# A change to a kernel

A Trainium2 kernel in Tile. Each change is traced through the code before it is run; then its result is given, and at the end why.

## The inputs

From the reference program:

~~~python
D_MODEL = 1024
BATCH = 1
SEQ = 2048
DEPTH = 1
CTX_LEN = 256
GRID_W = 64
CHUNK = 128
ROWS_PER_CHUNK = CHUNK // GRID_W
GM_HEADS = 8
GM_HEAD_DIM = 128
GM_WIDTH = GM_HEADS * GM_HEAD_DIM
SSD_HEADS = 16
SSD_HEAD_DIM = 64
SSD_WIDTH = SSD_HEADS * SSD_HEAD_DIM
SSD_STATE = 128
SSD_GROUPS = 2
SSD_HPG = SSD_HEADS // SSD_GROUPS
SSD_CONV = 5
SSD_CHUNK = 128
CONV_CH = SSD_WIDTH + 2 * SSD_GROUPS * SSD_STATE
SSD_IN_WIDTH = SSD_WIDTH + CONV_CH + 2 * SSD_HEADS
MIX_WIDTH = GM_WIDTH + SSD_WIDTH
IN_WIDTH = 2 * GM_WIDTH + SSD_IN_WIDTH
FFN_HIDDEN = -(-8 * D_MODEL // (3 * 256)) * 256
N_MOD = 6
EPS = 1e-6
kernel_name = "hybrid_gmlp_ssd_dit_block"
_first_inputs = setup_inputs
_narrow_inputs = setup_inputs
~~~

The reference program's inputs, by name, type and shape:

~~~text
x: float32 [1, 2048, 1024]
c: float32 [1, 1024]
ctx: float32 [1, 256, 1024]
c_ctx: float32 [1024]
w_ada: float32 [1, 1024, 6144]
b_ada: float32 [1, 6144]
norm1_w: float32 [1, 1024]
w_in: float32 [1, 1024, 4640]
gm_norm_w: float32 [1, 1024]
gm_ws: float32 [1, 8, 128, 128]
gm_bs: float32 [1, 8, 128]
conv_w: float32 [1, 5, 1536]
conv_b: float32 [1, 1536]
ssd_A_log: float32 [1, 2, 16]
ssd_dt_bias: float32 [1, 2, 16]
ssd_D: float32 [1, 16]
ssd_norm_w: float32 [1, 1024]
w_out: float32 [1, 2048, 1024]
norm2_w: float32 [1, 1024]
ffn_w13: float32 [1, 1024, 5632]
ffn_w2: float32 [1, 2816, 1024]
final_norm_w: float32 [1024]
~~~

## The kernel

This version passes the check below. Parts that the changes do not touch are left out, as marked.

~~~python
from contextlib import ExitStack
import concourse.bass as bass
import concourse.tile as tile
from concourse import bass_utils, mybir
from concourse._compat import with_exitstack
F32 = mybir.dt.float32
F32R = mybir.dt.float32r
I32 = mybir.dt.int32
AF = mybir.ActivationFunctionType
ALU = mybir.AluOpType
PSUM = bass.MemoryType.PSUM
P = 128
D = 1024
KT = D // P
SEQ = 2048
CTX = 256
NCH = SEQ // P
NCC = CTX // P
TB = 512
BLK = 1024
NH = 16
HD = 64
# ... lines 23 to 29 stand in the diff
NREC = 2
NX = 8
PRE = 3
NWP = 6
SIDE = 2.74
ADA0 = 4
NSK = 2
MOD1 = (1, 0, 1, 1, 0, 1, 1, 1)
XBC_ORDER = (8, 10, 9, 11, 0, 1, 2, 3, 4, 5, 6, 7)
HID = 2816
NJ = HID // P
EPS = 1e-6
GELU_C = 0.7978845608028654
GELU_A = 0.044715
U_XBC = 0
U_U = U_XBC + 12
U_V = U_U + 8
U_Z = U_V + 8
U_O = U_Z + 8
U_F = U_O + 16
N_UNITS = U_F + 3 * NJ
V_BADA = 0
V_N1 = 48
V_N2 = 56
V_FN = 64
V_SN = 72
V_GN = 80
V_CB = 88
V_CW = 100
V_N = V_CW + 60
C_LE = 0
C_GT = 128
C_GE = 256
C_LT = 384
C_ID = 512
C_N = 640
R_X = 0
R_B = 512
R_C = 640
R_WF = 768
R_WB = 896
R_N = 1024
@with_exitstack
def kernel_body(ctx: ExitStack, tc: tile.TileContext, xT, ctxp, cc, crow, wad1, wad2, vecs, rows,
                             gmb, wall, wdt, gmw, csts, outT, dbg=None):
    nc = tc.nc
# ... lines 76 to 89 stand in the diff
        return tpa.tile([P, 520], F32, name="tma", tag="tma")
    tmp = tma
    def xin():
        return xi.tile([P, 520], F32, name="xin", tag="xin")
    def sml():
        return sp.tile([P, 64], F32, name="sml", tag="sml")
    def mmp():
        return psm.tile([P, TB], F32, name="mmp", tag="mmp")
    def smp():
        return pss.tile([P, TB], F32, name="smp", tag="smp")
    def actt():
        return ap_.tile([P, 2, TB], F32R, name="actt", tag="actt")
    def bc(ap, n):
        return ap.broadcast_to(list(ap.shape[:-1]) + [n])
    rec = [[tc.dram_tile([4 if i < 4 else 2, P, R_N], F32, name=f"rec{i}{g}") for g in range(2)] for i in range(5)]
    fscr = [tc.dram_tile([1, 4 * 32 * P], F32, name=f"fscr{i}") for i in range(4)]
    hscr = [tc.dram_tile([P, D], F32, name=f"hscr{i}") for i in range(NCH)]
    zscr = [tc.dram_tile([P, D], F32, name=f"zscr{i}") for i in range(NCH)]
    mscr = [tc.dram_tile([P, SEQ], F32, name=f"mscr{i}") for i in range(8)]
    gmscr = [tc.dram_tile([P, SEQ], F32, name=f"gmscr{i}") for i in range(8)]
    sscr = [tc.dram_tile([D, TB], F32, name=f"sscr{i}") for i in range(4)]
    rscr = [tc.dram_tile([1, TB], F32, name=f"rscr{i}") for i in range(4)]
# ... lines 112 to 117 stand in the diff
    vec = keep.tile([P, V_N], F32, name="vec")
    ident = keep.tile([P, P], F32, name="ident")
    ones = keep.tile([P, P], F32, name="ones")
    V.memset(ones, 1.0)
    eps_t = keep.tile([P, 1], F32, name="eps_t")
    V.memset(eps_t, EPS)
    m_sb = keep.tile([P, 48, 2], F32, name="m_sb")
    a1 = keep.tile([P, KT, 2], F32, name="a1")
    a2 = keep.tile([P, KT], F32, name="a2")
    sc_t = keep.tile([P, KT, 2], F32, name="sc_t")
    S.activation(sc_t, cc_sb, AF.Tanh, scale=0.5)
    V.scalar_tensor_tensor(out=sc_t, in0=sc_t, scalar=1.0, in1=cc_sb, op0=ALU.add, op1=ALU.mult)
    def ada_load(n):
        for _ in range(n):
            w = actt().bitcast(F32).rearrange("p a b -> p (a b)")
            DMA.dma_start(w, wad1[len(ada_w)])
            ada_w.append(w)
    def ada_mm(nb, rs):
        pr = mmp()
        for k in range(KT):
            PE.matmul(pr[0:2, :], lhsT=sc_t[:, k, :], rhs=ada_w[nb * 4 + k // 2][:, (k % 2) * TB:(k % 2 + 1) * TB], start=(k == 0), stop=(k == KT - 1))
        r = tmp()
        V.tensor_scalar(out=r[0:2, :TB], in0=pr[0:2, :], scalar1=0.5, scalar2=None, op0=ALU.mult)
        rs.append(r)
    def ada_fin(rs):
        pt = smp()
        for i in range(16):
            PE.transpose(out=pt[:, 2 * i:2 * i + 2], in_=rs[i // 4][0:2, (i % 4) * P:(i % 4 + 1) * P], identity=ident[0:2, 0:2])
        V.tensor_tensor(out=m_sb[:, 0:16, :], in0=pt[:, :32].rearrange("p (a b) -> p a b", b=2),
                        in1=bc(vec[:, V_BADA:V_BADA + 16].rearrange("p (a o) -> p a o", o=1), 2), op=ALU.add)
    def ada_rest(mk):
        sb = []
        for i in range(2):
# ... lines 151 to 154 left out
            sb.append(r)
        mr = keep.tile([P, 32, 2], F32, name="mr")
        for i in range(32):
# ... lines 158 to 162 left out
            yield
        V.tensor_tensor(out=m_sb[:, 16:48, 0], in0=mr[:, :, 0], in1=mr[:, :, 1], op=ALU.add)
        V.tensor_tensor(out=m_sb[:, 16:48, 0], in0=m_sb[:, 16:48, 0], in1=vec[:, V_BADA + 16:V_BADA + 48], op=ALU.add)
        V.scalar_tensor_tensor(out=a2, in0=m_sb[:, 32:40, 0], scalar=1.0, in1=vec[:, V_N2:V_N2 + 8], op0=ALU.add, op1=ALU.mult)
# ... lines 167 to 173 left out
    def unit(u):
        assert order[upos[1]] == u
        upos[1] += 1
        while upos[0] < min(len(order), upos[1] + PRE):
            fifo.append(load_unit(order[upos[0]]))
            upos[0] += 1
        return fifo.pop(0)
    def load_unit(u):
        st = ws.tile([P, D], F32, name="ws", tag="ws")
        DMA.dma_start(st, wall[u])
        hi = wp.tile([P, D], F32R, name="whi", tag="whi")
        lo = wp.tile([P, D], F32R, name="wlo", tag="wlo")
        S.copy(hi, st)
        V.tensor_tensor(out=lo, in0=st, in1=hi.bitcast(F32), op=ALU.subtract)
        return hi, lo
    def mm3(ps, terms, late=False):
        n = len(terms)
        if late:
# ... lines 192 to 201 left out
    def newton(ms, w):
        y = sml()[:, :w]
        yi = y.bitcast(I32)
        a = sml()[:, :w]
        V.tensor_scalar(out=yi, in0=ms.bitcast(I32), scalar1=1, scalar2=None, op0=ALU.arith_shift_right)
        V.tensor_scalar(out=yi, in0=yi, scalar1=-1, scalar2=0x5F3759DF, op0=ALU.mult, op1=ALU.add)
        for _ in range(3):
# ... lines 209 to 212 left out
    def rstd_of(ps, n, mk):
        rb, t = mk(), mk()
        S.activation(rb[:, :n], ps[:, :n], AF.Ln, scale=1.0 / D, bias=eps_t)
        S.activation(rb[:, :n], rb[:, :n], AF.Exp, scale=-0.5)
        V.scalar_tensor_tensor(out=t[:, :n], in0=rb[:, :n], scalar=-0.5 / D, in1=rb[:, :n], op0=ALU.mult, op1=ALU.mult)
        V.scalar_tensor_tensor(out=t[:, :n], in0=ps[:, :n], scalar=EPS * D, in1=t[:, :n], op0=ALU.add, op1=ALU.mult)
        V.scalar_tensor_tensor(out=rb[:, :n], in0=t[:, :n], scalar=1.5, in1=rb[:, :n], op0=ALU.add, op1=ALU.mult)
        return rb
    def sq_acc(acc, x, mk, eng=V):
        sq = mk()
        S.activation(sq[:, :TB], x, AF.Square)
        if acc is None:
            return sq
        eng.tensor_tensor(out=acc[:, :TB], in0=acc[:, :TB], in1=sq[:, :TB], op=ALU.add)
        return acc
    def rstd_store(acc, dst, mk):
        ps = smp()
        PE.matmul(ps, lhsT=ones, rhs=acc[:, :TB], start=True, stop=True)
        rb = rstd_of(ps, TB, mk)
        DMA.dma_start(dst, rb[0:1, :TB])
    def stats_x(tb, mk):
        acc = None
        for k in range(KT):
            t = mk()
            DMA.dma_start(t[:, :TB], xT[k * P:(k + 1) * P, tb * TB:(tb + 1) * TB])
            acc = sq_acc(acc, t[:, :TB], mk)
            yield
        yield
        rstd_store(acc, rscr[tb], mk)
        yield
    def load_rb(src, mk):
        rb = mk()
        DMA.dma_start(rb[:, :TB], src.broadcast_to([P, TB]))
        return rb
    def modulate(xt, rb, dst, eng, a, sh):
        xt, rb = xt[:, :TB], rb[:, :TB]
        hi, lo = dst[:, 0, :], dst[:, 1, :]
        if eng is V:
            V.scalar_tensor_tensor(out=xt, in0=xt, scalar=a, in1=rb, op0=ALU.mult, op1=ALU.mult)
            S.activation(hi, xt, AF.Identity, bias=sh)
            V.scalar_tensor_tensor(out=lo, in0=xt, scalar=sh, in1=hi.bitcast(F32), op0=ALU.add, op1=ALU.subtract)
        else:
            G.tensor_tensor(out=xt, in0=xt, in1=rb, op=ALU.mult)
            S.activation(hi, xt, AF.Identity, scale=a, bias=sh)
            G.tensor_scalar(out=xt, in0=xt, scalar1=a, scalar2=sh, op0=ALU.mult, op1=ALU.add)
            V.tensor_tensor(out=lo, in0=xt, in1=hi.bitcast(F32), op=ALU.subtract)
    def load_h1(tb, rb):
        hs = []
        for k in range(KT):
            t = xin()
            DMA.dma_start(t[:, :TB], xT[k * P:(k + 1) * P, tb * TB:(tb + 1) * TB])
            h = actt()
            modulate(t, rb, h, (G, V)[MOD1[k]], a1[:, k, 0:1], m_sb[:, k, 0:1])
            hs.append(h)
        return hs
    def sum_sq(xs, n, eng=V):
        acc = None
        for x in xs:
            sq = tma()
            S.activation(sq[:, :n], x, AF.Square)
            if acc is not None:
                eng.tensor_tensor(out=acc[:, :n], in0=acc[:, :n], in1=sq[:, :n], op=ALU.add)
            else:
                acc = sq
        ps = smp()
        PE.matmul(ps[:, :n], lhsT=ones, rhs=acc[:, :n], start=True, stop=True)
        return rstd_of(ps, n, tma)
# ... lines 280 to 283 left out
    for k in range(KT):
        t = xin()
        DMA.dma_start(t[:, :TB], xT[k * P:(k + 1) * P, 2 * TB:3 * TB])
        x2s.append(t[:, :TB])
# ... lines 288 to 291 left out
    for i in range(KT // 2):
        t = wp.tile([P, D], F32R, name="wlo", tag="wlo").bitcast(F32)
        DMA.dma_start(t[:, :2 * NX2], ctxp[i])
        xcs.append(t[:, :2 * NX2])
    x3t = [wp.tile([P, D], F32R, name="whi", tag="whi").bitcast(F32) for _ in range(4)]
    x3s = [x3t[k // 2][:, (k % 2) * TB:(k % 2 + 1) * TB] for k in range(KT)]
    def first_units():
        fifo.append(load_unit(order[upos[0]]))
# ... lines 300 to 303 left out
    def scale(xs, rb, n, eng):
        for x in xs:
            eng.tensor_tensor(out=x, in0=x, in1=rb[:, :n], op=ALU.mult)
# ... lines 307 to 317 left out
    V.scalar_tensor_tensor(
        out=a1, in0=m_sb[:, 8:16, :], scalar=1.0,
        in1=bc(vec[:, V_N1:V_N1 + 8].rearrange("p (a o) -> p a o", o=1), 2), op0=ALU.add, op1=ALU.mult)
    cw = cst.tile([P, 12, 6], F32, name="cw")
    V.tensor_scalar(out=cw[:, :, 0:5], in0=vec[:, V_CW:V_CW + 60].rearrange("p (a b) -> p a b", b=5),
                    scalar1=0.5, scalar2=None, op0=ALU.mult)
    V.tensor_scalar(out=cw[:, :, 5], in0=vec[:, V_CB:V_CB + 12], scalar1=0.5, scalar2=None, op0=ALU.mult)
# ... lines 325 to 330 left out
    wd = tma()[:, :(KT + 1) * 32]
    G.memset(wd[:, KT * 32:], 0.0)
# ... lines 333 to 335 left out
    V.tensor_tensor(out=wd2[:, :, 1, :], in0=wd, in1=wd2[:, :, 0, :].bitcast(F32), op=ALU.subtract)
    sel = cst.tile([64, 32], F32, name="sel")
    V.tensor_tensor(out=sel, in0=ident[0:64, 0:32], in1=ident[0:64, 32:64], op=ALU.add)
    negA = cst.tile([P, 32], F32, name="negA")
    S.activation(negA, row[:, 32:64], AF.Exp)
    V.tensor_scalar(out=negA, in0=negA, scalar1=-1.0, scalar2=None, op0=ALU.mult)
# ... lines 342 to 349 left out
    def dt_block(c0, stat):
        nch = sum(n for n, _ in stat) // P
        dfs = []
        for n, xs in stat:
            pd = mmp()
            for k in range(KT):
                for h in range(2):
                    PE.matmul(pd[:, :n], lhsT=wd2f[:, k * 64:k * 64 + P], rhs=xs[k][h], start=(k == 0 and h == 0), stop=(k == KT - 1 and h == 1))
            df = tmp()
            S.copy(df[0:64, :n], pd[0:64, :n])
            dfs.append((df, n))
        yield
        ps = smp()
# ... lines 363 to 368 left out
        r = tma()
        e = tma()
        v3 = lambda t: t[:, :w].rearrange("p (a b) -> p a b", b=32)
        V.tensor_tensor(out=v3(r), in0=v3(ps), in1=row[:, 0:32].rearrange("p (o b) -> p o b", o=1).broadcast_to([P, nch, 32]), op=ALU.add)
        S.activation(e[:, :w], r[:, :w], AF.Abs)
        S.activation(e[:, :w], e[:, :w], AF.Exp, scale=-1.0)
        S.activation(e[:, :w], e[:, :w], AF.Ln, bias=1.0)
        dt = dt_sb[:, c0:c0 + nch, :]
        V.scalar_tensor_tensor(out=dt, in0=v3(r), scalar=0.0, in1=v3(e), op0=ALU.max, op1=ALU.add)
        a = r
        V.tensor_tensor(out=v3(a), in0=dt, in1=negA.rearrange("p (o b) -> p o b", o=1).broadcast_to([P, nch, 32]), op=ALU.mult)
# ... lines 380 to 387 left out
        V.tensor_scalar(out=nacs[:, cs, :], in0=acs[:, cs, 16:32], scalar1=-1.0, scalar2=None, op0=ALU.mult)
        for q in range(2):
# ... lines 390 to 392 left out
            t = tma()
# ... lines 394 to 397 left out
        V.tensor_tensor(out=ddt[:, cs, :], in0=ddt[:, cs, :], in1=dt, op=ALU.mult)
        S.activation(tot[:, cs, :], v3(pt), AF.Exp)
    def conv(raw, ch, n):
        acc = tma()
        S.activation(acc[:, :n], raw[:, 0:n], AF.Identity, scale=cw[:, ch, 0:1], bias=cw[:, ch, 5:6])
        for j in range(1, 5):
            V.scalar_tensor_tensor(out=acc[:, :n], in0=raw[:, j:j + n], scalar=cw[:, ch, j:j + 1], in1=acc[:, :n],
                                   op0=ALU.mult, op1=ALU.add)
        th = tma()
        S.activation(th[:, :n], acc[:, :n], AF.Tanh)
        V.scalar_tensor_tensor(out=acc[:, :n], in0=th[:, :n], scalar=1.0, in1=acc[:, :n], op0=ALU.add, op1=ALU.mult)
        return acc
    def to_tok(o, n, q, ch):
        g, coff = (ch // 4, R_X + (ch % 4) * P) if ch < 8 else (ch - 8, R_B)
        nt = n // P
        ps = smp()
        for c in range(nt):
            PE.transpose(out=ps[:, c * P:(c + 1) * P], in_=o[:, c * P:(c + 1) * P], identity=ident)
        t = tma()
# ... lines 417 to 419 left out
    def xbc(blk, hs, hc, tail):
        tb0 = blk * 2
        bt = {}
        def convs(ch, raws, rc):
            return (conv(rc, ch, 256) if rc is not None else None), [conv(raws[j], ch, TB) for j in range(2)]
        def finish(ch, oc, os):
            if oc is not None:
                to_tok(oc, 256, 4, ch)
                yield
            for j in range(2):
# ... lines 430 to 435 left out
                if ch >= 10:
# ... lines 437 to 443 left out
                    for roff, m in ((R_WF, C_LE), (R_WB, C_GE)):
                        t = tma()
# ... lines 446 to 449 left out
                yield
        def mm_ctx(ch, u, raws, rc):
# ... lines 452 to 455 left out
            S.copy(raws[0][:, 0:2], psc[:, 256:258])
            if ch < 10:
                S.copy(rc[:, 2:258], psc[:, 0:256])
                G.memset(rc[:, 0:2], 0.0)
                G.memset(rc[:, 258:260], 0.0)
        def mm_x(ch, u, raws, j, late=False):
            hi, lo = u
            ps = mmp()
            mm3(ps, [(hi[:, k * P:(k + 1) * P], lo[:, k * P:(k + 1) * P], hs[j][k][:, 0, :], hs[j][k][:, 1, :]) for k in range(KT)], late)
            S.copy(raws[j][:, 2:514], ps)
            if j == 0:
                G.tensor_copy(raws[1][:, 0:2], raws[0][:, 512:514])
                if blk == 1:
                    G.tensor_copy(halo[:, ch, :], raws[0][:, 2:4])
            else:
                G.tensor_copy(raws[0][:, 514:516], raws[1][:, 2:4])
                if blk == 1:
                    G.memset(raws[1][:, 514:516], 0.0)
                else:
                    G.tensor_copy(raws[1][:, 514:516], halo[:, ch, :])
        def bufs(ch):
            return [xin() for _ in range(2)], (tmp() if hc is not None and ch < 10 else None)
        pre = {}
        if hc is not None:
            for ch in XBC_ORDER[:NSK]:
                pre[ch] = (unit(U_XBC + ch),) + bufs(ch)
# ... lines 482 to 484 left out
        s1 = s2 = s3 = None
        for ch in XBC_ORDER:
            if s1 is not None:
                s3, s2 = s2, (s1[0],) + convs(*s1)
            if ch in pre:
                u, raws, rc = pre[ch]
                mm_x(ch, u, raws, 1, True)
                yield
            else:
                u = unit(U_XBC + ch)
                raws, rc = bufs(ch)
                if hc is not None:
                    mm_ctx(ch, u, raws, rc)
                else:
                    G.memset(raws[0][:, 0:2], 0.0)
                for j in range(2):
                    mm_x(ch, u, raws, j)
                    yield
                    if j == 0 and s3 is not None:
                        yield from finish(*s3)
                        s3 = None
            if s3 is not None:
                yield from finish(*s3)
                s3 = None
            s1 = (ch, raws, rc)
        next(tail)
        s1 = (s1[0],) + convs(*s1)
        yield from finish(*s2)
        next(tail, None)
        yield from finish(*s1)
# ... lines 515 to 517 left out
        V.scalar_tensor_tensor(out=s[:, :TB], in0=s[:, :TB], scalar=1.0, in1=ps, op0=ALU.add, op1=ALU.mult)
        S.activation(s[:, :TB], s[:, :TB], AF.Tanh, scale=GELU_C)
        V.scalar_tensor_tensor(out=s[:, :TB], in0=s[:, :TB], scalar=1.0, in1=ps, op0=ALU.add, op1=ALU.mult)
        return s
    def stat_terms(hs, c, us, off):
# ... lines 523 to 525 left out
        for k in range(KT):
            hi, lo = us[k // 2]
            fs = slice((k % 2) * TB, (k % 2 + 1) * TB)
            r.append((hs[j][k][:, 0, cs], hs[j][k][:, 1, cs], hi[:, fs], lo[:, fs]))
        return r
    def proj_u(blk, hs):
        for h0 in range(0, 8, 2):
            us = [unit(U_U + h0), unit(U_U + h0 + 1)]
            for j in range(2):
                ts_ = slice((blk * 2 + j) * TB, (blk * 2 + j + 1) * TB)
                for i, (hi, lo) in enumerate(us):
                    m = tmp()
                    DMA.dma_start(m[:, :TB], mscr[h0 + i][:, ts_])
                    ps = mmp()
                    mm3(ps, [(hi[:, k * P:(k + 1) * P], lo[:, k * P:(k + 1) * P], hs[j][k][:, 0, :], hs[j][k][:, 1, :]) for k in range(KT)])
                    t = gelu2(ps, tmp)
                    V.tensor_tensor(out=t[:, :TB], in0=t[:, :TB], in1=m[:, :TB], op=ALU.mult)
                    DMA.dma_start(gmscr[h0 + i][:, ts_], t[:, :TB])
                    yield
    def proj_v(blk, hs):
        def mixing(hh, j, vh):
            ts_ = slice((blk * 2 + j) * TB, (blk * 2 + j + 1) * TB)
            for h in range(4):
                hd = hh * 4 + h
                gw = sp.tile([P, 2, P], F32, name="gw", tag="gw", bufs=2)
# ... lines 551 to 555 left out
                m = tmp()
# ... lines 557 to 561 left out
        for hh in range(2):
            us = [unit(U_V + hh * 4 + i) for i in range(4)]
            for j in range(2):
                vh = []
                for c in range(4):
                    ps = mmp()
                    mm3(ps, stat_terms(hs, j * 4 + c, us, 0))
                    v = gelu2(ps, xin)
                    sq = tmp()
                    ms = sml()[:, :4]
# ... lines 572 to 577 left out
                    vh.append(v)
                    if c == 1 and prev is not None:
                        mixing(*prev)
                    yield
                prev = (hh, j, vh)
        mixing(*prev)
        yield
    def proj_z(blk, hs):
        for g in range(2):
            us = [unit(U_Z + g * 4 + i) for i in range(4)]
            for c in range(8):
                ps = mmp()
                mm3(ps, stat_terms(hs, c, us, 0))
                t = tmp()
                S.activation(t[:, :TB], ps, AF.Tanh, scale=0.5)
                V.scalar_tensor_tensor(out=t[:, :TB], in0=t[:, :TB], scalar=1.0, in1=ps, op0=ALU.add, op1=ALU.mult)
                DMA.dma_start(zscr[blk * 8 + c][:, g * TB:(g + 1) * TB], t[:, :TB])
                yield
    def state_in(rc, g, ci, d):
        xd = tma()
        o = d * 16 + g * 8
        V.tensor_tensor(out=xd[:, :TB].rearrange("p (a b) -> p a b", b=HD),
                        in0=rc[:, R_X:R_X + TB].rearrange("p (a b) -> p a b", b=HD),
                        in1=bc(ddt[:, ci, o:o + 8].rearrange("p (a o) -> p a o", o=1), HD), op=ALU.mult)
        ps = smp()
        PE.matmul(ps, lhsT=rc[:, R_B:R_B + P], rhs=xd[:, :TB], start=True, stop=True)
        return ps
    def state_step(pool, rc, g, ci, d, h):
        ps = state_in(rc, g, ci, d)
        if h is None:
# ... lines 608 to 611 left out
        t = tma()
        V.tensor_tensor(out=t[:, :TB].rearrange("p (a b) -> p a b", b=HD), in0=h.rearrange("p (a b) -> p a b", b=HD),
                        in1=bc(tot[:, ci, o:o + 8].rearrange("p (a o) -> p a o", o=1), HD), op=ALU.mult)
        V.tensor_tensor(out=h, in0=t[:, :TB], in1=ps, op=ALU.add)
# ... lines 616 to 622 left out
    def ssd_ctx(rp, hp):
        for g in range(2):
            c0, c1 = load_rec(rp, 16, g, False), load_rec(rp, 17, g, False)
            for d, order in ((0, ((16, c0), (17, c1))), (1, ((17, c1), (16, c0)))):
# ... lines 627 to 630 left out
                yield
    def ssd_bwd(rp, hp, chunks):
        for c in chunks:
            for g in range(2):
# ... lines 635 to 638 left out
                yield
# ... lines 640 to 643 left out
    def y_seg(st, c, g):
        rc = st["rc"]
        Gt = []
        for q in range(2):
            h0 = g * 8 + q * 4
            fb, bb = tma()[:, :TB], tma()[:, :TB]
# ... lines 650 to 652 left out
            A = tma()[:, :TB]
            for e in range(4):
                es = slice(e * P, (e + 1) * P)
                h = h0 + e
                S.activation(bb[:, es], bb[:, es], AF.Identity, bias=nacs[:, c, h:h + 1])
# ... lines 658 to 661 left out
            G.tensor_tensor(out=A, in0=A, in1=fb, op=ALU.mult)
            Gt.append(A)
            yield
        st["G"] = Gt
        if c < NCH - 1:
            xd = tma()[:, :TB]
            G.tensor_tensor(out=h3(xd), in0=h3(rc[:, R_X:R_X + TB]), in1=hv(ddt[:, c, g * 8:g * 8 + 8]), op=ALU.mult)
            st["xd"] = xd
        hb = tma()[:, :TB]
        DMA.dma_start(hb, hscr[c][:, g * TB:(g + 1) * TB])
        st["hb"] = hb
        yield
    def y_out(st, c, g, ms):
        rc, Gt, hb = st["rc"], st["G"], st["hb"]
        h = hst[(0, g)]
        py, pf, pb = smp(), smp(), smp()
# ... lines 678 to 682 left out
        ya, yb = tma()[:, :TB], hb
        V.tensor_tensor(out=h3(ya), in0=h3(pf), in1=hv(eac[:, c, g * 8:g * 8 + 8]), op=ALU.mult)
        V.tensor_tensor(out=h3(yb), in0=h3(pb), in1=hv(eac[:, c, 16 + g * 8:16 + g * 8 + 8]), op=ALU.mult)
        yield
        if c < NCH - 1:
            pS = smp()
            PE.matmul(pS, lhsT=rc[:, R_B:R_B + P], rhs=st["xd"], start=True, stop=True)
            G.tensor_tensor(out=h3(h), in0=h3(h), in1=hv(tot[:, c, g * 8:g * 8 + 8]), op=ALU.mult)
            V.tensor_tensor(out=h, in0=h, in1=pS, op=ALU.add)
        V.tensor_tensor(out=ya, in0=ya, in1=yb, op=ALU.add)
        V.tensor_tensor(out=ya, in0=ya, in1=py, op=ALU.add)
        G.tensor_tensor(out=h3(yb), in0=h3(rc[:, R_X:R_X + TB]), in1=hv(row[:, 64 + g * 8:64 + g * 8 + 8]), op=ALU.mult)
        V.tensor_tensor(out=ya, in0=ya, in1=yb, op=ALU.add)
        yield
        zt = tma()[:, :TB]
        DMA.dma_start(zt, zscr[c][:, g * TB:(g + 1) * TB])
        V.tensor_tensor(out=ya, in0=ya, in1=zt, op=ALU.mult)
        S.activation(zt, ya, AF.Square, accum_out=ms[:, g:g + 1])
        yield
        return ya
    def y_norm(ys, ms):
        V.tensor_scalar(out=ms, in0=ms, scalar1=1.0 / TB, scalar2=4 * EPS, op0=ALU.mult, op1=ALU.add)
# ... lines 705 to 707 left out
        yield
    def y_store(ys, c):
        for g in range(2):
# ... lines 711 to 713 left out
            t = tma()[:, :TB]
# ... lines 715 to 717 left out
            yield
    def ssd_y(rp):
        its = [(c, g) for c in range(NCH) for g in range(2)]
        st = {}
        st[0] = y_load(rp, *its[0])
        yield from y_seg(st[0], *its[0])
        st[1] = y_load(rp, *its[1])
        ys, ms, norm, store = [], None, None, None
        for i, (c, g) in enumerate(its):
            if i + 1 < len(its):
                yield from y_seg(st[i + 1], *its[i + 1])
            if norm is not None:
                yield from y_norm(*norm[:2])
                norm, store = None, (norm[0], norm[2])
            if g == 0:
                ys, ms = [], sml()[:, :2]
            y = yield from y_out(st.pop(i), c, g, ms)
            ys.append(y)
            if i + 2 < len(its):
                st[i + 2] = y_load(rp, *its[i + 2])
            if store is not None and g == 0:
                yield from y_store(*store)
                store = None
            if g == 1:
                norm = (ys, ms, c)
        yield from y_norm(*norm[:2])
        yield from y_store(norm[0], norm[2])
    def load_mix(tb, half):
        hj = []
        for k in range(KT):
            t = xin()
            if half == 0:
                DMA.dma_start(t[:, :TB], gmscr[k][:, tb * TB:(tb + 1) * TB])
                sn = 0.5
            else:
                DMA.dma_start(t[:, :TB], sscr[tb][k * P:(k + 1) * P, :])
                sn = vec[:, V_SN + k:V_SN + k + 1]
            a = actt()
            S.activation(a[:, 0, :], t[:, :TB], AF.Copy, scale=sn)
# ... lines 757 to 763 stand in the diff
            us = [unit(U_O + half * 8 + m0), unit(U_O + half * 8 + m0 + 1)]
            for j in range(2):
                ts_ = slice((blk * 2 + j) * TB, (blk * 2 + j + 1) * TB)
                for i, (hi, lo) in enumerate(us):
                    m = m0 + i
                    ps = mmp()
                    mm3(ps, [(hi[:, k * P:(k + 1) * P], lo[:, k * P:(k + 1) * P], hs[j][k][:, 0, :], hs[j][k][:, 1, :]) for k in range(KT)])
                    t = tmp()
                    DMA.dma_start(t[:, :TB], xT[m * P:(m + 1) * P, ts_] if half == 0 else x2scr[m][:, ts_])
                    V.scalar_tensor_tensor(out=t[:, :TB], in0=ps, scalar=m_sb[:, 16 + m, 0:1], in1=t[:, :TB], op0=ALU.mult, op1=ALU.add)
                    DMA.dma_start(x2scr[m][:, ts_], t[:, :TB])
                    if pend is not None:
# ... lines 776 to 786 stand in the diff
        for i in range(total):
            if i == total - lead:
                box.extend(fn())
            if next(gen, 0) is StopIteration:
                break
            yield
        yield from gen
    def run(*gens):
        live = [[g, r, 0.0] for g, r in gens]
        main = live[0]
        done = set()
        while len(done) < len(live):
            for i, l in enumerate(live):
                if i in done:
                    continue
                l[2] += l[1] if main[0] is not None else 1
                while l[2] >= 1:
                    l[2] -= 1
                    try:
                        next(l[0])
                    except StopIteration:
                        done.add(i)
                        break
    def chain(*gens):
        for g in gens:
            yield from g
    cctx = ExitStack()
    cp = cctx.enter_context(tc.tile_pool(name="ctxp", bufs=1))
    hcp = [cp.tile([P, 2, 2, NX2], F32R, name=f"hc{k}") for k in range(KT // 2)]
    hc = [hcp[k // 2][:, k % 2, :, :] for k in range(KT)]
    hs = [[], []]
    def put(x, dst, n, a, sh):
        S.activation(dst[:, 0, n], x, AF.Identity, scale=a, bias=sh)
        G.tensor_scalar(out=x, in0=x, scalar1=a, scalar2=sh, op0=ALU.mult, op1=ALU.add)
        V.tensor_tensor(out=dst[:, 1, n], in0=x, in1=dst[:, 0, n].bitcast(F32), op=ALU.subtract)
    for k in range(KT):
        h = actt()
        put(x2s[k], h, slice(0, TB), a1[:, k, 0:1], m_sb[:, k, 0:1])
        hs[0].append(h)
    for i, t in enumerate(xcs):
        ks = slice(2 * i, 2 * i + 2)
        t3 = t.rearrange("p (a b) -> p a b", a=2)
        for k in range(2):
            V.scalar_tensor_tensor(out=t3[:, k, 0:CTX], in0=t3[:, k, 0:CTX], scalar=a1[:, 2 * i + k, 1:2], in1=rbc[:, 0:CTX], op0=ALU.mult, op1=ALU.mult)
            V.tensor_scalar(out=t3[:, k, 0:CTX], in0=t3[:, k, 0:CTX], scalar1=m_sb[:, 2 * i + k, 1:2], scalar2=None, op0=ALU.add)
        V.tensor_tensor(out=t3[:, :, CTX:NX2], in0=t3[:, :, CTX:NX2],
                        in1=rbc[:, CTX:NX2].rearrange("p (o b) -> p o b", o=1).broadcast_to([P, 2, 2]), op=ALU.mult)
        V.tensor_tensor(out=t3[:, :, CTX:NX2], in0=t3[:, :, CTX:NX2], in1=bc(a1[:, ks, 0:1], 2), op=ALU.mult)
        V.tensor_tensor(out=t3[:, :, CTX:NX2], in0=t3[:, :, CTX:NX2], in1=bc(m_sb[:, ks, 0:1], 2), op=ALU.add)
        S.copy(hcp[i][:, :, 0, :], t3)
        V.tensor_tensor(out=hcp[i][:, :, 1, :], in0=t3, in1=hcp[i][:, :, 0, :].bitcast(F32), op=ALU.subtract)
    rb3 = sum_sq(x3s, TB, G)
    for k in range(KT):
        h = actt()
        V.tensor_tensor(out=x3s[k], in0=x3s[k], in1=rb3[:, :TB], op=ALU.mult)
        put(x3s[k], h, slice(0, TB), a1[:, k, 0:1], m_sb[:, k, 0:1])
        hs[1].append(h)
    def stat(hs_):
        return [(TB, [(h[:, 0, :], h[:, 1, :]) for h in hj]) for hj in hs_]
    for _ in xbc(1, hs, hc, dt_block(8, stat(hs) + [(CTX, [(h[:, 0, 0:CTX], h[:, 1, 0:CTX]) for h in hc])])):
        pass
    cctx.close()
    rp = mix.enter_context(tc.tile_pool(name="recp", bufs=NREC))
    hp = mix.enter_context(tc.tile_pool(name="hp", bufs=1))
    LEAD = 8
    h0 = []
    run((chain(proj_v(1, hs), proj_u(1, hs), early(proj_z(1, hs), 16, LEAD, lambda: [load_h1(j, load_rb(rscr[j], tmp)) for j in range(2)], h0)), 1),
        (chain(ssd_ctx(rp, hp), ssd_bwd(rp, hp, range(15, 7, -1)), stats_x(0, tma), stats_x(1, tma), ada_rest(tma)), 1.4))
    hs = h0
    for _ in xbc(0, hs, None, dt_block(0, stat(hs))):
        pass
    m1, m0, s0, s1, h2 = [], [], [], [], []
    run((chain(proj_z(0, hs), proj_v(0, hs), early(proj_u(0, hs), 16, 6, lambda: [load_mix(2, 0), load_mix(3, 0)], m1),
               early(out_half(1, 0, m1), 16, 4, lambda: [load_mix(0, 0), load_mix(1, 0)], m0),
# ... lines 861 to 876 stand in the diff
        return hlw.tile([P, D], F32R, name="hl4", tag="hl4")
    def split(x, hi, lo, eng=V):
        S.copy(hi, x)
        eng.tensor_tensor(out=lo, in0=x, in1=hi.bitcast(F32), op=ALU.subtract)
    def sub(o, a, b, eng):
        eng.tensor_tensor(out=o, in0=a, in1=b, op=ALU.subtract)
# ... lines 883 to 947 stand in the diff
            ms_ = slice(k * P, (k + 1) * P)
            t = hl[p, k]
            PE.matmul(ps, lhsT=hi[:, ms_], rhs=t[:, 0, :], start=first and k == 0, stop=False, skip_group_check=not first)
            PE.matmul(ps, lhsT=hi[:, ms_], rhs=t[:, 1, :], start=False, stop=False, skip_group_check=not first)
            PE.matmul(ps, lhsT=lo[:, ms_], rhs=t[:, 0, :], start=False, stop=k == 3, skip_group_check=not first)
    def w2_sums(i):
        a, b = w4(), w4()
        DMA.dma_start(a, wall[U_F + 3 * (2 * i) + 2])
        DMA.dma_start(b, wall[U_F + 3 * (2 * i + 1) + 2])
        s1, s2, s4 = t2(), t2(), t2()
        add(s1, a[:, A1], b[:, A1], G)
        sub(s2, s1, a[:, A0], G)
        sub(s4, b[:, A0], s2, G)
# ... lines 961 to 969 stand in the diff
            s = st[t] = {"A": mmp(), "B": smp()}
            f1_mm(s["A"], ws_[t], hl, 1, True)
            s["s1"] = t2()
            S.copy(s["s1"], s["A"])
            f1_mm(s["B"], ws_[t], hl, 2, True)
            add(s["s1"], s["B"], s["s1"], V)
        def stage_y(t):
            s = st[t]
            s["C"] = smp()
            f1_mm(s["A"], ws_[t], hl, 6, False)
            s["u2"] = t2()
            S.copy(s["u2"], s["A"])
            f1_mm(s["C"], ws_[t], hl, 5, True)
            s["c22"] = t2()
            S.copy(s["c22"], s["C"])
            f1_mm(s["A"], ws_[t], hl, 7, False)
            add(s["c22"], s["A"], s["c22"], V)
            S.activation(s["c22"], s["c22"], AF.Silu)
        def stage_z(t):
            s = st.pop(t)
            f1_mm(s["C"], ws_[t], hl, 3, False)
            add(s["u2"], s["C"], s["u2"], V)
            V.tensor_tensor(out=s["u2"], in0=s["u2"], in1=s["c22"], op=ALU.mult)
            f1_mm(s["A"], ws_.pop(t), hl, 4, False)
            S.activation(s["c22"], s["A"], AF.Silu)
            V.tensor_tensor(out=s["s1"], in0=s["s1"], in1=s["c22"], op=ALU.mult)
            act[t] = (s["s1"], s["u2"])
            if t % 2:
                (b11, b12), (b21, b22) = act.pop(t - 1), act.pop(t)
                t1, tt = t2(), t2()
                sub(t1, b12, b11, V)
                sub(tt, b22, t1, V)
                sub(b12, b22, b12, V)
                t4 = t2()
                sub(t4, b21, tt, V)
                for q, x in ((1, b11), (2, b21), (6, tt), (5, t1), (7, b12), (3, b22), (4, t4)):
                    DMA.dma_start(ascr[blk][t // 2][AQ[q]], x)
        for t in range(NJ + 1):
            if t + 2 < NJ:
                raws[t + 2] = f1_load(t + 2)
            if t + 1 < NJ:
                ws_[t + 1] = f1_prep(raws.pop(t + 1))
            if t < NJ:
                stage_x(t)
            if t > 0:
# ... lines 1015 to 1020 stand in the diff
        NK = NJ // 2
        steps = [(p, i) for p in STR_P for i in range(NK)]
        raw, rdy = {}, {}
        bank = {}
        x2 = {}
        def load(n):
            p, i = steps[n]
            w = raw[n] = w4()
            DMA.dma_start(w[:, A0], ascr[blk][i][AQ[p]])
            if p in WQ:
                src_ = wscr[i][WQ[p]]
            else:
                hh, c = {1: (2 * i, A0), 2: (2 * i + 1, A0), 4: (2 * i + 1, A1)}[p]
                src_ = wall[U_F + 3 * hh + 2][:, c]
            DMA.dma_start(w[:, A1], src_)
        def prep(n):
            w = raw.pop(n)
            hi, lo = hl4(), hl4()
            split(w, hi, lo)
            rdy[n] = (hi, lo)
        def upd(p, m):
            j, mo = {1: (0, 0), 2: (0, 0), 6: (1, 0), 3: (1, 0), 5: (1, 4), 7: (1, 4), 4: (0, 4)}[p]
            if (j, mo + m) not in x2:
                x = x2[j, mo + m] = t2()
                DMA.dma_start(x, x2scr[mo + m][:, (blk * 2 + j) * TB:(blk * 2 + j + 1) * TB])
            x = x2[j, mo + m]
            V.scalar_tensor_tensor(out=x, in0=bank[p][m], scalar=m_sb[:, 40 + mo + m, 0:1], in1=x, op0=ALU.mult, op1=ALU.add)
        acc = [None, None]
        LD, PP = 4, 2
        for n in range(LD):
            load(n)
        for n in range(PP):
            prep(n)
        for n, (p, i) in enumerate(steps):
            if n + LD < len(steps):
                load(n + LD)
            if n + PP < len(steps):
                prep(n + PP)
            if i == 0:
                bank[p] = bank[1] if p in (6, 7, 4) else bank[5] if p == 3 else [mmp() if p == 1 else smp() for _ in range(4)]
            hi, lo = rdy.pop(n)
            fst, lst, cont = i == 0 and p in (1, 2, 5), i == NK - 1, p not in (1, 2, 5)
            for m in range(4):
                ms_ = slice(TB + m * P, TB + (m + 1) * P)
                PE.matmul(bank[p][m], lhsT=hi[:, ms_], rhs=hi[:, A0], start=fst, stop=False, skip_group_check=cont)
                PE.matmul(bank[p][m], lhsT=hi[:, ms_], rhs=lo[:, A0], start=False, stop=False, skip_group_check=cont)
                PE.matmul(bank[p][m], lhsT=lo[:, ms_], rhs=hi[:, A0], start=False, stop=lst, skip_group_check=cont)
            if i == NK - 1:
                for m in range(4):
                    upd(p, m)
                    j, mm = {2: (0, m), 7: (1, 4 + m), 3: (1, m), 4: (0, 4 + m)}.get(p, (None, None))
                    if j is not None:
                        acc[j] = sq_acc(acc[j], x2[j, mm], t2, (G, V)[j] if p != 4 else V)
                if p == 3:
                    final(blk, 1, x2, acc[1])
                if p == 4:
                    final(blk, 0, x2, acc[0])
            next(side, None)
        for _ in side:
            pass
    def final(blk, j, x2, acc):
        ts_ = slice((blk * 2 + j) * TB, (blk * 2 + j + 1) * TB)
        ps = smp()
        PE.matmul(ps, lhsT=ones, rhs=acc[:, :TB], start=True, stop=True)
        rb = rstd_of(ps, TB, t2)
        for k in range(KT):
            x = x2[j, k]
            V.scalar_tensor_tensor(out=x, in0=x, scalar=vec[:, V_FN + k:V_FN + k + 1], in1=rb[:, :TB], op0=ALU.mult, op1=ALU.mult)
            DMA.dma_start(outT[k * P:(k + 1) * P, ts_], x)
    def slow(g, skip, every):
        for _ in range(skip):
            yield
# ... lines 1093 to 1105 stand in the diff
    g = {k: np.asarray(v) for k, v in inputs.items()}
    def col(a):
        return np.ascontiguousarray(a.reshape(-1, P).T)
    def stat_units(w):
        k, n = w.shape
        return w.reshape(KT, P, n // P, P).transpose(2, 1, 0, 3).reshape(n // P, P, KT * P)
    def move_units(w):
        return w.reshape(4, 2, P, 2, TB).transpose(3, 0, 2, 1, 4).reshape(8, P, 2 * TB)
    w_in = g["w_in"][0]
    wo = g["w_out"][0]
    w13 = g["ffn_w13"][0]
    w2 = g["ffn_w2"][0]
    f = np.empty((NJ, 3, P, D), w2.dtype)
    f[:, 0] = stat_units(w13[:, :HID])
    f[:, 1] = stat_units(w13[:, HID:])
    f[:, 2] = w2.reshape(NJ, P, D)
    wall = np.concatenate([
        stat_units(w_in[:, 3072:4608]), stat_units(w_in[:, 0:1024]), move_units(w_in[:, 1024:2048]),
        move_units(w_in[:, 2048:3072]), stat_units(wo[:D]), stat_units(wo[D:]), f.reshape(3 * NJ, P, D)])
    vecs = np.concatenate([
        col(g["b_ada"][0]), col(g["norm1_w"][0]), col(g["norm2_w"][0]), col(g["final_norm_w"]), col(g["ssd_norm_w"][0]),
        col(g["gm_norm_w"][0]), col(g["conv_b"][0]),
        g["conv_w"][0].reshape(5, 12, P).transpose(2, 1, 0).reshape(P, 60)], axis=1)
    rows = np.concatenate([g["ssd_dt_bias"][0].reshape(-1), g["ssd_A_log"][0].reshape(-1), g["ssd_D"][0]])[None]
    i = np.arange(P)
    cs = np.zeros((P, C_N), np.float32)
    cs[:, C_LE:C_LE + P] = i[:, None] <= i[None]
    cs[:, C_GT:C_GT + P] = i[:, None] > i[None]
# ... lines 1134 to 1136 left out
    out = {
        "xT": g["x"][0].T,
        "ctxp": np.concatenate([g["ctx"][0].T, g["x"][0].T[:, BLK - 2:BLK]], axis=1).reshape(4, 2, P, CTX + 2).transpose(0, 2, 1, 3).reshape(4, P, 2 * (CTX + 2)),
# ... lines 1140 to 1147 left out
def kernel(**inputs):
# ... lines 1149 to 1154 left out
    for name, a in lay.items():
        arrays[f"in_{name}_dram"] = a
        args.append(nc.dram_tensor(f"in_{name}_dram", a.shape, mybir.dt.from_np(a.dtype), kind="ExternalInput").ap())
    args.append(nc.dram_tensor("out_0_dram", (D, SEQ), F32, kind="ExternalOutput").ap())
# ... lines 1159 to 1162 left out
~~~

## The check

Each version is built for the chip and then run in the instruction-level simulator with its race detector on. The run must end, and the outputs must be finite and agree with the reference within bounds. A version can fail by a data race, a semaphore race, a deadlock, NaN or inf, wrong values, a read of memory that it has not written, or a refusal by the build. The simulator fills memory that was never written with NaN and refuses most reads of bytes that still belong to an earlier tile. Tile gives a tile its slot at its first write; tiles of one tag take their slots in the order in which the code first writes them, while other ready work may be reordered; a deadlock over slots is found when the kernel is built.

## Change 1, to the kernel above

~~~diff
--- before.py
+++ after.py
@@ -23,7 +23,8 @@
 STR_P = (1, 2, 6, 5, 7, 3, 4)
 AQ = {p: i for i, p in enumerate(STR_P)}
 WQ = {6: 0, 5: 1, 7: 2, 3: 3}
-NT2 = 18
+NT2A = 14
+NT2B = 3
 NW4 = 5
 NHL = 9
 NTMA = 14
@@ -76,14 +77,14 @@
     V, S, G, PE, DMA = nc.vector, nc.scalar, nc.gpsimd, nc.tensor, nc.sync
     keep = ctx.enter_context(tc.tile_pool(name="keep", bufs=1))
     pjs = ctx.enter_context(ExitStack())
-    wp = pjs.enter_context(tc.tile_pool(name="wp", bufs=NWP))
-    ws = pjs.enter_context(tc.tile_pool(name="ws", bufs=2))
-    ap_ = pjs.enter_context(tc.tile_pool(name="act", bufs=16))
-    xi = pjs.enter_context(tc.tile_pool(name="xin", bufs=NX))
-    sp = pjs.enter_context(tc.tile_pool(name="sml", bufs=8))
+    wp = pjs.enter_context(tc.tile_pool(name="wp", bufs=NWP, side="right"))
+    ws = pjs.enter_context(tc.tile_pool(name="ws", bufs=2, side="right"))
+    ap_ = pjs.enter_context(tc.tile_pool(name="act", bufs=16, side="right"))
     psm = ctx.enter_context(tc.tile_pool(name="psm", bufs=4, space=PSUM))
     pss = ctx.enter_context(tc.tile_pool(name="pss", bufs=4, space=PSUM))
     mix = ctx.enter_context(ExitStack())
+    xi = mix.enter_context(tc.tile_pool(name="xin", bufs=NX))
+    sp = mix.enter_context(tc.tile_pool(name="sml", bufs=8))
     cst = mix.enter_context(tc.tile_pool(name="cst", bufs=1))
     tpa = mix.enter_context(tc.tile_pool(name="tmpa", bufs=NTMA))
     def tma():
@@ -112,6 +113,7 @@
     r2scr = [tc.dram_tile([1, TB], F32, name=f"r2scr{i}") for i in range(4)]
     x2scr = [tc.dram_tile([P, SEQ], F32, name=f"x2scr{i}") for i in range(8)]
     ascr = [[tc.dram_tile([7, P, TB], F32, name=f"ascr{b}_{i}") for i in range(NJ // 2)] for b in range(2)]
+    cscr = {(p, k): tc.dram_tile([P, TB], F32, name=f"cscr{p}_{k}") for p in STR_P[2:] for k in range(4)}
     wscr = [tc.dram_tile([4, P, TB], F32, name=f"wscr{i}") for i in range(NJ // 2)]
     cc_sb = keep.tile([P, KT, 2], F32, name="cc_sb")
     DMA.dma_start(cc_sb, cc)
@@ -757,7 +759,7 @@
             V.scalar_tensor_tensor(out=a[:, 1, :], in0=t[:, :TB], scalar=sn, in1=a[:, 0, :].bitcast(F32), op0=ALU.mult, op1=ALU.subtract)
             hj.append(a)
         return hj
-    def out_half(blk, half, hs):
+    def out_half(blk, half, hs, tmp=tma, last=None, last_acc=None):
         acc = [None, None]
         pend = None
         for m0 in range(0, 8, 2):
@@ -776,11 +778,14 @@
                         rstd_store(*pend)
                         pend = None
                     if half == 1:
-                        acc[j] = sq_acc(acc[j], t[:, :TB], tmp)
+                        acc[j] = sq_acc(acc[j], t[:, :TB], last_acc if last_acc and j == 1 and m == 0 else tmp)
                         if m == 7:
                             pend = (acc[j], r2scr[blk * 2 + j], tmp)
                             if j == 1:
-                                rstd_store(*pend)
+                                if last is None:
+                                    rstd_store(*pend)
+                                else:
+                                    last.append(pend)
                                 pend = None
                     yield
     def early(gen, total, lead, fn, box):
@@ -861,16 +866,20 @@
                early(out_half(0, 0, m0), 16, 4, lambda: [load_mix(0, 1), load_mix(1, 1)], s0),
                early(out_half(0, 1, s0), 16, 2, lambda: [load_mix(2, 1), load_mix(3, 1)], s1)), 1),
         (chain(ssd_bwd(rp, hp, range(7, -1, -1)), ssd_y(rp)), SIDE))
-    for _ in out_half(1, 1, s1):
-        pass
     mix.close()
-    pjs.close()
-    hlp = ctx.enter_context(tc.tile_pool(name="hlp", bufs=1, reuse_waits="tile"))
-    t2p = ctx.enter_context(tc.tile_pool(name="t2p", bufs=NT2, reuse_waits="tile"))
+    t2a = ctx.enter_context(tc.tile_pool(name="t2a", bufs=NT2A, reuse_waits="tile"))
+    hla = ctx.enter_context(tc.tile_pool(name="hla", bufs=1, reuse_waits="tile"))
     w4p = ctx.enter_context(tc.tile_pool(name="w4p", bufs=NW4, reuse_waits="tile"))
-    hlw = ctx.enter_context(tc.tile_pool(name="hlw", bufs=NHL, reuse_waits="tile"))
+    t2n = [0]
+    late = []
+    accp = ctx.enter_context(tc.tile_pool(name="accp", bufs=1, reuse_waits="tile"))
+    def acc1():
+        return accp.tile([P, TB], F32, name="acc1", tag="acc1")
     def t2():
-        return t2p.tile([P, TB], F32, name="t2", tag="t2")
+        t2n[0] += 1
+        if late and t2n[0] % (NT2A + NT2B) >= NT2A:
+            return late[0].tile([P, TB], F32, name="t2", tag="t2")
+        return t2a.tile([P, TB], F32, name="t2", tag="t2")
     def w4():
         return w4p.tile([P, D], F32, name="w4", tag="w4")
     def hl4():
@@ -883,65 +892,94 @@
     def add(o, a, b, eng):
         eng.tensor_tensor(out=o, in0=a, in1=b, op=ALU.add)
     A0, A1 = slice(0, TB), slice(TB, D)
-    def prep_hl(blk):
-        hl = {(p, k): hlp.tile([P, 2, TB], F32R, name=f"hl{p}_{k}", tag=f"hl{p}_{k}") for p in STR_P for k in range(4)}
+    hl = {}
+    def hl_tiles(ps):
+        for p in ps:
+            pool = hla if p in STR_P[:2] else hlb
+            for k in range(4):
+                hl[p, k] = pool.tile([P, 2, TB], F32R, name=f"hl{p}_{k}", tag=f"hl{p}_{k}")
+    def prep_hl(blk, ps):
         rb = []
         for j in range(2):
             r = t2()
             DMA.dma_start(r, r2scr[blk * 2 + j].broadcast_to([P, TB]))
             rb.append(r)
-        def gen():
-            for k in range(4):
-                h = {}
-                for q in (0, 1):
-                    for j in range(2):
-                        kk = k + 4 * q
-                        x = t2()
-                        DMA.dma_start(x, x2scr[kk][:, (blk * 2 + j) * TB:(blk * 2 + j + 1) * TB])
-                        V.scalar_tensor_tensor(out=x, in0=x, scalar=a2[:, kk:kk + 1], in1=rb[j], op0=ALU.mult, op1=ALU.mult)
-                        S.activation(x, x, AF.Identity, bias=m_sb[:, 24 + kk, 0:1])
-                        h[q, j] = x
-                def put2(p, x, eng=V):
+        for k in range(4):
+            h = {}
+            for q in (0, 1):
+                for j in range(2):
+                    kk = k + 4 * q
+                    x = t2()
+                    DMA.dma_start(x, x2scr[kk][:, (blk * 2 + j) * TB:(blk * 2 + j + 1) * TB])
+                    V.scalar_tensor_tensor(out=x, in0=x, scalar=a2[:, kk:kk + 1], in1=rb[j], op0=ALU.mult, op1=ALU.mult)
+                    S.activation(x, x, AF.Identity, bias=m_sb[:, 24 + kk, 0:1])
+                    h[q, j] = x
+            def put2(p, x):
+                if p in ps:
                     t = hl[p, k]
-                    split(x, t[:, 0, :], t[:, 1, :], eng)
-                put2(1, h[0, 0])
-                put2(2, h[1, 0])
-                t1 = t2()
-                sub(t1, h[0, 1], h[0, 0], V)
-                tt = t2()
-                sub(tt, h[1, 1], t1, V)
-                put2(6, tt)
-                put2(5, t1)
-                sub(h[0, 1], h[1, 1], h[0, 1], G)
-                sub(tt, h[1, 0], tt, G)
-                put2(7, h[0, 1])
-                put2(3, h[1, 1])
-                put2(4, tt)
-                yield
-        return hl, gen()
+                    split(x, t[:, 0, :], t[:, 1, :])
+                else:
+                    DMA.dma_start(cscr[p, k], x)
+            yield 0
+            put2(1, h[0, 0])
+            put2(2, h[1, 0])
+            t1 = t2()
+            sub(t1, h[0, 1], h[0, 0], V)
+            tt = t2()
+            sub(tt, h[1, 1], t1, V)
+            put2(6, tt)
+            put2(5, t1)
+            yield 0
+            sub(h[0, 1], h[1, 1], h[0, 1], G)
+            t4 = tt if 7 in ps else t2()
+            sub(t4, h[1, 0], tt, G)
+            put2(7, h[0, 1])
+            put2(3, h[1, 1])
+            put2(4, t4)
+            yield 1
+    def hl_back(p):
+        xs = []
+        for k in range(4):
+            x = t2()
+            DMA.dma_start(x, cscr[p, k])
+            xs.append(x)
+        return xs
+    def hl_split(p, xs):
+        for k in range(4):
+            split(xs[k], hl[p, k][:, 0, :], hl[p, k][:, 1, :])
     def f1_load(jj):
         u, g = w4(), w4()
         DMA.dma_start(u, wall[U_F + 3 * jj + 1])
         DMA.dma_start(g, wall[U_F + 3 * jj])
         return u, g
-    def f1_prep(raw):
+    def f1_parts(raw, out):
         u, g = raw
         uh, ul = hl4(), hl4()
         split(u, uh, ul)
+        out.update({1: (uh[:, A0], ul[:, A0]), 2: (uh[:, A1], ul[:, A1])})
         sx = w4()
         add(sx[:, A1], g[:, A0], g[:, A1], G)
         sub(sx[:, A0], sx[:, A1], u[:, A0], G)
+        yield
         s4 = t2()
         sub(s4, u[:, A1], sx[:, A0], G)
         sub(g[:, A0], u[:, A0], g[:, A0], G)
         sh, sl = hl4(), hl4()
         split(sx, sh, sl)
+        out.update({6: (sh[:, A0], sl[:, A0]), 5: (sh[:, A1], sl[:, A1])})
+        yield
         gh, gl = hl4(), hl4()
         split(g, gh, gl)
+        out.update({7: (gh[:, A0], gl[:, A0]), 4: (gh[:, A1], gl[:, A1])})
+        yield
         s4t = hl4()
         split(s4, s4t[:, A0], s4t[:, A1])
-        return {1: (uh[:, A0], ul[:, A0]), 2: (uh[:, A1], ul[:, A1]), 6: (sh[:, A0], sl[:, A0]), 5: (sh[:, A1], sl[:, A1]),
-                7: (gh[:, A0], gl[:, A0]), 4: (gh[:, A1], gl[:, A1]), 3: (s4t[:, A0], s4t[:, A1])}
+        out[3] = (s4t[:, A0], s4t[:, A1])
+    def f1_prep(raw):
+        out = {}
+        for _ in f1_parts(raw, out):
+            pass
+        return out
     def f1_mm(ps, w, hl, p, first):
         hi, lo = w[p]
         for k in range(4):
@@ -961,9 +999,8 @@
         sub(a[:, A1], a[:, A0], a[:, A1], G)
         for q, s in ((5, s1), (6, s2), (3, s4), (7, a[:, A1])):
             DMA.dma_start(wscr[i][WQ[q]], s)
-    def ffn1(blk, hl):
-        raws = {0: f1_load(0), 1: f1_load(1)}
-        ws_ = {0: f1_prep(raws.pop(0))}
+    def ffn1(blk, raws, first=None):
+        ws_ = {0: first or f1_prep(raws.pop(0))}
         st = {}
         act = {}
         def stage_x(t):
@@ -1015,6 +1052,8 @@
                 stage_z(t - 1)
             if t < NJ:
                 stage_y(t)
+            if blk == 0 and t == 0:
+                rstd_store(*box.pop())
             if blk == 0 and t % 2 == 1:
                 w2_sums(t // 2)
     def ffn2(blk, side):
@@ -1093,13 +1132,46 @@
         for _ in g:
             for _ in range(every):
                 yield
-    hl, g = prep_hl(0)
-    for _ in g:
-        pass
-    ffn1(0, hl)
-    hl, g = prep_hl(1)
-    ffn2(0, slow(g, 2, 10))
-    ffn1(1, hl)
+    box = []
+    raws = {}
+    back = {}
+    def border():
+        hl_tiles(STR_P[:2])
+        for i in prep_hl(0, STR_P[:2]):
+            yield
+        raws[0] = f1_load(0)
+        yield
+        raws[1] = f1_load(1)
+        back[6] = hl_back(6)
+    run((out_half(1, 1, s1, t2, box, acc1), 1), (border(), 1))
+    pjs.close()
+    hlw = ctx.enter_context(tc.tile_pool(name="hlw", bufs=NHL, reuse_waits="tile", side="right"))
+    hlb = ctx.enter_context(tc.tile_pool(name="hlb", bufs=1, reuse_waits="tile", side="right"))
+    late.append(ctx.enter_context(tc.tile_pool(name="t2b", bufs=NT2B, reuse_waits="tile", side="right")))
+    w0 = {}
+    parts = f1_parts(raws.pop(0), w0)
+    hl_tiles(STR_P[2:])
+    next(parts)
+    back[5] = hl_back(5)
+    next(parts)
+    hl_split(6, back[6])
+    back[7] = hl_back(7)
+    hl_split(5, back[5])
+    next(parts)
+    back[3] = hl_back(3)
+    hl_split(7, back[7])
+    next(parts, None)
+    back[4] = hl_back(4)
+    hl_split(3, back[3])
+    hl_split(4, back[4])
+    ffn1(0, raws, w0)
+    def prep_1():
+        hl_tiles(STR_P)
+        for i in prep_hl(1, STR_P):
+            if i:
+                yield
+    ffn2(0, slow(prep_1(), 2, 10))
+    ffn1(1, {0: f1_load(0), 1: f1_load(1)})
     ffn2(1, iter(()))
 def _layout(inputs):
     import numpy as np
~~~

### Trace

1. The diff, hunk by hunk.
 - Constants: `NT2 = 18` becomes `NT2A = 14`, `NT2B = 3`.
 - Pools: wp, ws and act go to `side="right"`; xin and sml move into `mix`.
 - `cscr`: 20 DRAM tiles `[P, TB]` for p in (6, 5, 7, 3, 4), k in 0..3.
 - `out_half`: gains parameters `tmp`, `last`, `last_acc`; the last rstd can be deferred.
 - After `mix.close()`: left pools t2a(14), hla, w4p and accp(1). `t2()` counts calls in `t2n` and picks t2a or `late[0]` by `t2n % 17`.
 - `prep_hl` takes a set `ps` and sends the other products to `cscr`; `hl_back` and `hl_split` restore them; `f1_parts` is a generator.
 - `ffn1` takes `raws` and `first`, and runs `rstd_store(*box.pop())` at t=0.
 - Tail: out_half(1,1) is interleaved with `border()`; pjs closes; hlw, hlb and t2b open on the right; the splits run, then the ffn calls.

2. Space. After `pjs.close()`: t2a 14×2048 = 28672, hla 8×4096 = 32768, w4p 5×4096 = 20480, accp 2048, hlw 9×4096 = 36864, hlb 20×4096 = 81920, t2b 3×2048 = 6144. The sum is 208896 bytes. The passing version held hlp 114688, t2p 36864, w4p 20480, hlw 36864 = 208896, so the total is equal. Before the close, the left side holds 83968 and the right side 12×4096 + 2×4096 + 16×4096 = 122880. That is 206848, smaller. Space closes.

3. Do the moved pools still serve their readers? out_half(1,1) now runs after `mix.close()` and gets `tmp` = t2. Its `unit()` uses wp and ws, still open, and `s1` was filled in act by `load_mix` inside the earlier run. Nothing printed in it takes a tile from xin, sml or tma. Closed by the call `out_half(1, 1, s1, t2, box, acc1)`.

4. Does border read what out_half still writes? It reads `r2scr[0]`, `r2scr[1]` and x2scr columns of blk 0, finished by out_half(0,1). out_half(1,1) writes the blk 1 columns. `r2scr[3]` is written at ffn1 t=0 and first read by prep_1 in ffn2(0). `cscr[p, k]` is written by `put2` before `hl_back(p)` reads it, through DRAM tiles that carry dependencies. These close.

5. Names. `hl` is filled by `hl_tiles((1, 2))`, then by `hl_tiles(STR_P[2:])` once hlb exists. w0 receives keys 1, 2, 6, 5, 7, 4, 3 before ffn1. After `raws.pop(0)`, key 1 remains for t=0. w4 demand: raws 0 and 1 take 4 slots, sx the fifth. Fine.

6. How many t2 calls come before ffn2(0)? The pool choice depends on it.
 - out_half(1,1): 16 t tiles, 15 sq (the one at j=1, m=0 goes to acc1), 2 in the one rstd_store = 33.
 - border: 2 rb, 4×(4 x + t1 + tt + t4) = 28, `hl_back(6)` 4 = 34. The count is 67, all in t2a since `late` is empty.
 - hl_back of 5, 7, 3, 4 gives 16, and s4 gives 1: the count is 84.
 - ffn1(0): 21 s4, 22×3 = 66 (s1, u2, c22), 11×3 = 33 in odd stage_z, 11×3 = 33 in w2_sums, 2 in the rstd at t=0 = 155. The count is 239.

7. Can ffn1 stick? s1 of an even t is held until stage_z(t+1). From it to t4 is 15 calls, or 17 for t=0 with the added rstd, so t4 is at offset 14 or 16. Two calls 17 apart reuse the same place in the split (14 in t2a and 3 in t2b per 17 calls), so no release needs a call at offset 17. The first trip is tight yet closes. PSUM at t=0: B, C and the rstd bank are 3 of 4 pss slots.

8. ffn2(0), 77 steps, side generator `slow(prep_1(), 2, 10)`: prep work at steps 2, 12, 22, 32. Calls from 240, with r = n % 17:
 - step 2: rb 240–241, k=0 uses 242–247 (r 2–9).
 - step 10, upd p=1: x2[0,0..3] = 248–251 (r 10–13).
 - step 12: k=1, 252–257. 252–254 are in t2b and temporary.
 - step 21, p=2: acc[0] = 258, sq 259–261.
 - step 22: k=2, 262–267.
 - step 32, upd p=6: x2[1,0] = 268 (r 13, t2a); x2[1,1] = 269, x2[1,2] = 270, x2[1,3] = 271 (r 14, 15, 16), all in t2b.
 - step 32, side: k=3, 272–277 (r 0–5). Live in t2a: 2 rb, 4 x2[0], acc[0], x2[1,0], 6 from prep = 14, just enough.
 - step 43, upd p=5: x2[1,4..7] = 278–281 (r 6–9).
 - step 54, p=7: acc[1] = 282, sq 283–285 (r 10–13).
 - step 65, p=3, m=0: `sq_acc(acc[j], x2[j, mm], t2, ...)` calls t2 with n = 286. 286 = 16×17 + 14, so r = 14 and the tile belongs to t2b.

9. Are any of t2b's three slots free for 286? They hold x2[1,1], x2[1,2] and x2[1,3]. After p=6 these are used by `upd(3, m)`, by `sq_acc` at p=3, and lastly by `final(blk, 1, x2, acc[1])`: `V.scalar_tensor_tensor(out=x, ..., in1=rb[:, :TB])` and the DMA to outT. rb comes from `PE.matmul(ps, lhsT=ones, rhs=acc[:, :TB])`, and acc[1] must include the square in tile 286. Thus 286 waits for a release from final, and final waits for 286. Free slots in t2a do not help, as the pool was chosen at the call.

10. Could reordering break the cycle? Every link is a data dependence or a slot hold, so no ordering of ready work helps. The old single pool of 18 held 12 x2, two acc and a temporary at that point, 15 in all, which is why it ran. Recheck of the count: `if i: yield` in prep_1 skips only the yields of 0, so each side step is one whole k with 6 calls (with 7 in ps, t4 is tt). 239+8+4+6+4+6+4+6+4+4 = 285; the next is 286. It stands.

11. Weighing. Space, names, DRAM order and the interleaved head close. The slot cycle in t2b at p=3 of ffn2(0) is certain on every schedule, and slot allocation happens while building, ahead of any value being computed. The forecast is a deadlock over slots, found by the build.

Verdict before the run: it deadlocks (chance of passing: 4 in 100).

### Result

The version deadlocked.

~~~text
DeadlockException: Deadlock detected!
Tile t2_19187 (needed by I-19188, InstActivation from kernel.py::225) is waiting for a slot of tag 't2' (without tag= or offset=, a tile's tag is its name) of pool 't2b' (bufs=3); all of that tag's slots are held by t2_18483, t2_18486, t2_18489.
Tile mmp_19519 (needed by I-19521, InstMatmult from kernel.py::988) is waiting for a slot of tag 'mmp' (without tag= or offset=, a tile's tag is its name) of pool 'psm' (bufs=4); all of that tag's slots are held by mmp_17685, mmp_17686, mmp_17687, mmp_17688.
Tile w4_19495 (needed by I-19497, InstDMACopy from kernel.py::953) is waiting for a slot of tag 'w4' (without tag= or offset=, a tile's tag is its name) of pool 'w4p' (bufs=5); all of that tag's slots are held by w4_19465, w4_19469, w4_19470, w4_19477, w4_19494.
If the tiles on a line above must be live at the same time, raise bufs= for their tag or give some of them another tag.
  line 1231, in kernel: with tile.TileContext(nc) as tc:
~~~

## Trying a fix

Steps 8 and 9 of the trace found it: `t2_19187`, needed at line 225 in `sq_acc`, is call 286 and wants pool `t2b` (bufs=3), while `t2_18483`, `t2_18486` and `t2_18489` are `x2[1,1]` to `x2[1,3]`, held until `final`.

~~~diff
--- before.py
+++ after.py
@@ -881,4 +881,8 @@
             return late[0].tile([P, TB], F32, name="t2", tag="t2")
         return t2a.tile([P, TB], F32, name="t2", tag="t2")
+    def t2l():
+        return t2a.tile([P, TB], F32, name="t2", tag="t2")
+    def t2s():
+        return (late[0] if late else t2a).tile([P, TB], F32, name="t2", tag="t2")
     def w4():
         return w4p.tile([P, D], F32, name="w4", tag="w4")
@@ -902,5 +906,5 @@
         rb = []
         for j in range(2):
-            r = t2()
+            r = t2s()
             DMA.dma_start(r, r2scr[blk * 2 + j].broadcast_to([P, TB]))
             rb.append(r)
@@ -910,5 +914,5 @@
                 for j in range(2):
                     kk = k + 4 * q
-                    x = t2()
+                    x = t2l()
                     DMA.dma_start(x, x2scr[kk][:, (blk * 2 + j) * TB:(blk * 2 + j + 1) * TB])
                     V.scalar_tensor_tensor(out=x, in0=x, scalar=a2[:, kk:kk + 1], in1=rb[j], op0=ALU.mult, op1=ALU.mult)
@@ -924,7 +928,7 @@
             put2(1, h[0, 0])
             put2(2, h[1, 0])
-            t1 = t2()
+            t1 = t2s()
             sub(t1, h[0, 1], h[0, 0], V)
-            tt = t2()
+            tt = t2l()
             sub(tt, h[1, 1], t1, V)
             put2(6, tt)
@@ -932,5 +936,5 @@
             yield 0
             sub(h[0, 1], h[1, 1], h[0, 1], G)
-            t4 = tt if 7 in ps else t2()
+            t4 = tt if 7 in ps else t2l()
             sub(t4, h[1, 0], tt, G)
             put2(7, h[0, 1])
@@ -1081,5 +1085,5 @@
             j, mo = {1: (0, 0), 2: (0, 0), 6: (1, 0), 3: (1, 0), 5: (1, 4), 7: (1, 4), 4: (0, 4)}[p]
             if (j, mo + m) not in x2:
-                x = x2[j, mo + m] = t2()
+                x = x2[j, mo + m] = t2l()
                 DMA.dma_start(x, x2scr[mo + m][:, (blk * 2 + j) * TB:(blk * 2 + j + 1) * TB])
             x = x2[j, mo + m]
@@ -1110,5 +1114,5 @@
                     j, mm = {2: (0, m), 7: (1, 4 + m), 3: (1, m), 4: (0, 4 + m)}.get(p, (None, None))
                     if j is not None:
-                        acc[j] = sq_acc(acc[j], x2[j, mm], t2, (G, V)[j] if p != 4 else V)
+                        acc[j] = sq_acc(acc[j], x2[j, mm], t2l if acc[j] is None else t2s, (G, V)[j] if p != 4 else V)
                 if p == 3:
                     final(blk, 1, x2, acc[1])
@@ -1122,5 +1126,5 @@
         ps = smp()
         PE.matmul(ps, lhsT=ones, rhs=acc[:, :TB], start=True, stop=True)
-        rb = rstd_of(ps, TB, t2)
+        rb = rstd_of(ps, TB, t2s)
         for k in range(KT):
             x = x2[j, k]
~~~

In ffn2(0), `t2a` now peaks at 14: four x2[0], acc[0], four x2[1] and five prep tiles at step 32, then twelve x2 and two acc. `t2b` peaks at 3, two rb plus t1 or one square; `final` takes 2. The counter's new phase is harmless, since ffn1 lifetimes stay below 17 calls. Space is unchanged. The exact fit, and a fault in ffn1(1) or in values that the deadlock hid, remain the risks, but passing is likely. Chance of passing: 85 in 100.

The patched version passed the check.

The run confirms that the patched version builds and agrees with the reference in the simulator; it was not run on a chip. The patch cures the fault. While two rb tiles sit in `t2b`, the squares at p = 2 take its one remaining slot one after another. "ffn1 lifetimes stay below 17 calls" is false: in `ffn1(0, ...)` some s1 tiles live past the 17th call, harmlessly, since their DMA does not need t4.

## Why change 1 failed

The rule, from the message and the check: when every slot of a tag is held, Tile can give one only after a holder's last use has finished, so at least one holder's last use must not depend on the tile that waits. The choice `if late and t2n[0] % (NT2A + NT2B) >= NT2A` looks at the call count alone, not at how long a tile lives. Before the change, one pool of `NT2 = 18` let every square take any free slot. The `mmp` and `w4` lines of the message are likely downstream, in `ffn1(1, ...)`.

On a chip. The build stops while the instructions are being ordered, so no program exists and nothing reaches a chip.

The trace in hindsight. The forecast before the run was right, by the true cause: steps 8 and 9 decided it. Step 7 is false where it says "From it to t4 is 15 calls" and "t4 is at offset 14 or 16". For t = 0 the offset is 16, but for even t from 2 to 18 the calls t1, tt and t4 of stage_z(t-1) also come in between, which gives offset 17. Its closing holds all the same: the DMA of that s1 does not need t4. The patched version, which passed, bears this out, though it runs `ffn1(0, ...)` at another phase of the counter. The space totals of step 2 recount correctly.

To carry over. When one tile tag is split over two pools by a call counter, number the calls through each phase and see which long-lived tiles land together in the small pool; where they fill that pool, a short-lived tile routed there must not be needed before any of them can end.
